# A change to a kernel

A Trainium2 kernel in raw Bass. Each change is traced through the code before it is run; then its result is given, and at the end why.

## The inputs

From the reference program:

~~~python
D_MODEL = 2048
BATCH = 1
SEQ = 256
DEPTH = 2
W_CONV = D_MODEL // 2
HEAD_DIM = 64
N_Q_HEADS = (D_MODEL // 2) // HEAD_DIM
N_KV_HEADS = N_Q_HEADS // 4
GQA_GROUP = N_Q_HEADS // N_KV_HEADS
W_ATT = N_Q_HEADS * HEAD_DIM
W_KV = N_KV_HEADS * HEAD_DIM
W_MIX = W_CONV + W_ATT
IN_SPLITS = [W_CONV, W_CONV, W_CONV, W_ATT, W_KV, W_KV, W_ATT]
W_IN = sum(IN_SPLITS)
CONV_WIDTH = 31
CONV_PAD = CONV_WIDTH // 2
WINDOW = 128
BLK = 128
NUM_BUCKETS = 32
MAX_DISTANCE = 128
PLE_DIM = 256
EPS = 1e-6
NEG = -1e30
DEPTH_2 = 1
D_MIX = D_MODEL
RWKV_HEAD = 64
RWKV_WIDTH = D_MIX // 2
RWKV_HEADS = RWKV_WIDTH // RWKV_HEAD
DECAY_LORA = 64
AAA_LORA = 64
GATE_LORA = 160
GN_EPS = 64e-5
QK_NOPE = 128
QK_ROPE = 64
V_HEAD = 128
MLA_WIDTH = D_MIX - RWKV_WIDTH
MLA_HEADS = MLA_WIDTH // V_HEAD
Q_LORA = 512
KV_LORA = 512
ROPE_THETA = 10000.0
Q_BLOCK = 128
D_FF = 5632
CONV_W = 3
NORM_EPS = 1e-6
NEG_INF = -1e30
D_IN = sum(IN_SPLITS_2)
_drawn_inputs = setup_inputs
def setup_inputs(seed=0):
    out = dict(first_inputs(seed))
    for name, value in second_inputs(seed + 1).items():
        if name != "x":
            out[name + "_2"] = value
    return out
def setup_inputs(seed=0):
    import zlib
    import numpy as np
    out = dict(_drawn_inputs(seed))
    spreads = {}
    factors = {'norm_g': 4.811,
     'conv_b': 3.686,
     'cln_g': 6.134,
     'cln_b': 7.198,
     'sink': 8.0,
     'pe_g': 3.612,
     'rwkv_w2_2': 32.399,
     'rwkv_k_k_2': 15.575,
     'rwkv_gn_w_2': 11.149,
     'rwkv_gn_b_2': 31.183,
     'mla_q_norm_g_2': 8.0,
     'mla_kv_norm_g_2': 5.586,
     'ffn_conv_b_2': 19.193,
     'rwkv_k_a_2': 3.38,
     'ffn_norm_g_2': 5.172}
    for name, (base, spread) in spreads.items():
        noise = np.random.default_rng([zlib.crc32(name.encode()), seed]).standard_normal(out[name].shape)
        drawn = base * np.exp(spread * noise) if base else spread * noise
        out[name] = jnp.asarray(drawn.astype(out[name].dtype))
    for name, factor in factors.items():
        out[name] = (out[name] * factor).astype(out[name].dtype)
    return out
~~~

## The kernel

This version passes the check below. Parts that the changes do not touch are left out, as marked.

~~~python
import numpy as np
from contextlib import ExitStack
import concourse.bass as bass
from concourse import mybir
F32 = mybir.dt.float32
F32R = mybir.dt.float32r
I32 = mybir.dt.int32
ALU = mybir.AluOpType
ACT = mybir.ActivationFunctionType
AX = mybir.AxisListType
P = 128
D = 2048
T = 256
KB = D // P
DEPTH = 2
HEADS, KV_HEADS, DH = 16, 4, 64
TAPS, PAD = 31, 15
BUCKETS, MAX_DIST, WINDOW = 32, 128, 128
CB = 1024 // P
# ... lines 20 to 25 left out
MLA_H, NOPE, ROPE, VH = 8, 128, 64, 128
# ... lines 27 to 29 left out
CH = 32
# ... lines 31 to 35 left out
SHIFTED = 27
# ... lines 37 to 48 left out
    at = 0
# ... lines 50 to 62 left out
        self.sem = ctx.enter_context(nc.semaphore(name))
# ... lines 64 to 70 left out
        now.sem, now.base = self.sem, self.base
# ... lines 72 to 106 left out
def program(nc, xT, pT, weights, params, sinks, rel_bias, lora, positions, consts, onehot, band_mask, masks, inv_freq, table, chunk_mats, out):
    ctx = ExitStack()
    with ctx:
        word = 0
        def place(name, shape, dtype=F32, at=None):
            nonlocal word
            n = int(np.prod(shape[1:]))
            n = (n + 7) // 8 * 8
            if at is None:
                at, word = word, word + n
            assert 4 * (at + n) <= room, (name, at + n, room // 4)
            return nc.alloc_sbuf_tensor_at(name, list(shape), dtype, offset=base + 4 * at)
# ... lines 119 to 126 left out
        ones = place("ones", [P, P])
# ... lines 128 to 135 left out
        t1 = place("t1", [P, T + 8])
# ... lines 137 to 141 left out
        st = place("st", [P, 3, 32])
# ... lines 143 to 146 left out
        ps = ctx.enter_context(nc.psum_tensor("ps", [P, 8, 512], F32))
# ... lines 148 to 154 left out
        hi_done, lo_done, mm_done, ev_done = sig("hi_done"), sig("lo_done"), sig("mm_done"), sig("ev_done")
# ... lines 156 to 163 left out
        def spread(x, n, at=1):
# ... lines 165 to 168 left out
        def sp_unit(sp, u0, j, i=0):
            sp.wait_ge(mm_done.sem, 4 * i + (u0 + j + 1))
            load_unit(sp, u0 + j + RING, None if isinstance(i, int) and i == 0 else 4 * i + (u0 + j + RING))
        def act_split(act, u0, j, i=0):
# ... lines 173 to 175 left out
        def dve_split(v_, u0, j, i=0, width=UNIT):
# ... lines 177 to 180 left out
        def pool_split(pool, u0, j, i=0):
# ... lines 182 to 201 left out
        def act_cross(act, u0, j, i, b, read, bank=None):
# ... lines 203 to 206 left out
        def pe_unit(pe, u0, j, i, op, kb=KB, k0=0, start=True, stop=True, bank=None, need=1, ready=None, wide=False, order=None, free=False, within=None, filler=None):
# ... lines 208 to 228 left out
        def units(eng, u0, n, body, chain=None, per=0, head=0):
# ... lines 230 to 390 left out
        ml, wi, ch, no = {}, {}, {}, {}
# ... lines 392 to 400 left out
        def phase_front(l, u0, op, nxt, ready=None, summed=None):
# ... lines 402 to 404 left out
            probsT, keysT = att_probsT[l % 2], att_keysT[l % 2]
# ... lines 406 to 422 left out
            def _(sp):
                def bias(h):
# ... lines 425 to 449 left out
            def _(act):
                def gate(m):
                    kind, n = SLOTS[m]
                    src = {"glu": t1[:, 0:T], "bz": bz_s[:, n % 3, :], "az": az[:, n % CB, :]}[kind]
# ... lines 454 to 458 left out
                def put_sink(h):
                    dst = sm[:, :, T:T + 1].rearrange("p (e q) o -> p e (q o)", e=2)
                    act.activation(dst, spread(sink[:, 2 * h:2 * h + 2], 2, 2), ACT.Copy).then_inc(fr["sink"].sem, 1)
                def exps(h):
                    s = st[:, h % 3, :]
                    act.wait_ge(*fr["top"](h + 1))
                    act.activation(s[:, 4:8], s[:, 0:4], ACT.Copy, scale=-1.0).then_inc(fr["neg"].sem, 1)
                    act.wait_ge(*fr["neg"](h + 1))
                    for x in range(4):
                        ins = act.activation(sm[:, x, :], sm[:, x, :], ACT.Exp, bias=s[:, 4 + x:5 + x], accum_out=s[:, 12 + x:13 + x])
                    ins.then_inc(fr["exps"].sem, 1)
                    if h + 1 < PAIRS:
                        act.wait_ge(*fr["exps"](h + 1))
                        put_sink(h + 1)
# ... lines 473 to 563 left out
            def _(v):
# ... lines 565 to 571 left out
                def evict(m):
                    kind, n = SLOTS[m]
                    src = ps[:, (u0 + m) % 2, 0:T]
                    if m < 36:
                        v.wait_ge(*read(m + 1))
                        v.wait_ge(ev_done.sem, u0 + m + 2)
                        src = ps[:, 5, T:2 * T]
                        link(v.tensor_tensor(src, ps[:, bank_of(m), 0:T], halves[m % 2][:, 0:T], ALU.add))
                    else:
                        v.wait_ge(mm_done.sem, u0 + m + 1)
                        v.wait_ge(*fr["gate"](GATED.index(m - 1) + 1))
                        src = ps[:, 6, T:2 * T]
# ... lines 584 to 586 left out
                    else:
                        dst = {"glu": t1[:, 0:T], "v": v_s[:, n % 2, :], "k": k_s[:, n % 2, :], "q": q_s[:, n % 2, :], "bz": bz_s[:, n % 3, :],
# ... lines 589 to 591 left out
                def gated(m):
# ... lines 593 to 595 left out
                    dst, src = {"glu": (a_in[:, PAD:PAD + T], t0[:, 0:T]), "bz": (bz_s[:, n % 3, :], bz_s[:, n % 3, :]), "az": (az[:, n, :], az[:, n, :])}[kind]
# ... lines 597 to 623 left out
                def biased(h):
                    s = st[:, h % 3, :]
                    v.wait_ge(*fr["scores"](h + 1))
                    v.wait_ge(*bias_in[h % 2](16 * (h // 2 + 1)))
                    v.wait_ge(*fr["sink"](h + 1))
                    if h:
                        v.wait_ge(*fr["probsT"](h))
                    for e in range(2):
                        rows = bias_t[:, h % 2, e, 0:T]
                        dims = [list(d) for d in rows.ap]
                        both = bass.AP(tensor=rows.tensor, offset=rows.offset + T - 1, ap=[dims[0], [P, 2], [-1, T]])
                        ins = v.scalar_tensor_tensor(sm[:, 2 * e:2 * e + 2, 0:T], ps[:, 2 + e, :].rearrange("p (q t) -> p q t", q=2), DH ** -0.5, both,
                                                     ALU.mult, ALU.add)
                    ins.then_inc(fr["biased"].sem, 1)
                    v.wait_ge(*fr["biased"](h + 1))
                    v.tensor_reduce(s[:, 0:4], sm[:, :, :], axis=AX.X, op=ALU.max).then_inc(fr["top"].sem, 1)
# ... lines 640 to 733 left out
            def _(pe):
                def scores(h):
                    pe.wait_ge(ev_done.sem, u0 + SLOTS.index(("q", h)) + 3)
                    if h == 0:
                        pe.wait_ge(*fr["k_read"](1))
                        pe.wait_ge(*fr["v_read"](1))
                    for qb in range(2):
                        for e in range(2):
                            r = slice(DH * e, DH * e + DH)
                            mm = pe.matmul(ps[:, 2 + e, qb * T:qb * T + T], q_s[r, h % 2, qb * P:qb * P + P], keysT[r, h // 2, :], start=True, stop=True)
                    mm.then_inc(fr["scores"].sem, 1)
# ... lines 745 to 750 left out
                    mm.then_inc(fr["probsT"].sem, 1)
# ... lines 752 to 833 left out
        def residual_step(v, link, c, add, nxt, gain, new, written, summed):
# ... lines 835 to 843 left out
            if nxt is not None and gain is not None:
                link(v.tensor_scalar(nxt[:, c, 0:T], h, gain[:, c, :], None, ALU.mult))
                v.scalar_tensor_tensor(nxt[:, c, T:2 * T], h, gain[:, c, :], nxt[:, c, 0:T].bitcast(F32), ALU.mult, ALU.subtract).then_inc(written.sem, 1)
            elif nxt is not None:
                link(v.tensor_scalar(nxt[:, c, 0:T], h, 1.0, None, ALU.mult))
                v.tensor_tensor(nxt[:, c, T:2 * T], h, nxt[:, c, 0:T].bitcast(F32), ALU.subtract).then_inc(written.sem, 1)
        nx_done = sig("nx_done")
        def phase_residual(u0, op, nxt, gain=None, gated=False, per_block=1, kb=KB, e_gain=None, e_front=None, squares=0, ready=None, flip=0, wide=False, order=None, early=None):
# ... lines 852 to 872 left out
            def _(act):
                def body(j, i, m):
# ... lines 875 to 885 left out
                    if gated:
                        if isinstance(i, int) and m == 0:
                            act.wait_ge(ev_done.sem, u0 + 2)
                        act.wait_ge(added.sem, added.base + 4 * i + j + 1)
                        act.activation(t1[:, 0:T], ps[:, 4 + (u0 + j) % 2, 0:T], ACT.Tanh, scale=0.5).then_inc(ev_done.sem, 1)
                def square(j, i):
# ... lines 892 to 895 left out
                    if squares == 2:
                        act.activation(sq2[:, 0, :], h, ACT.Square)
                        act.activation(sq2[:, 1, :], h, ACT.Square, scale=second_gain[:, c, :]).then_inc(squared.sem, 1)
                    else:
                        act.activation(sq[:, :], h, ACT.Square).then_inc(squared.sem, 1)
                def e_square(j, i, m):
                    body(j, i, m)
                    for x in range(2):
                        n = 8 * i + 2 * j + x if not isinstance(i, int) else 2 * m + x
                        act.activation(e_sq[:, n, :], e_raw[:, n, :], ACT.Square, scale=2.0).then_inc(e_squared.sem, 1)
# ... lines 906 to 918 left out
            def _(v):
# ... lines 920 to 922 left out
                def body(j, i, m):
                    u = u0 + j
                    opened = early is not None and isinstance(i, int)
                    if not isinstance(i, int) or LEAD * opened <= m < NU - LEAD - u0:
                        if gated:
                            v.wait_ge(mm_done.sem, 4 * i + (u + 1))
                            if isinstance(i, int) and m == 0:
                                v.wait_ge(ev_done.sem, u0 + 2)
                            add_halves(v, u % 2, ps[:, 4 + u % 2, 0:T]).then_inc(added.sem, 1)
                        dve_split(v, u0, j, i)
                    if (j + 1) % per_block == 0:
# ... lines 934 to 939 left out
                        if gated:
                            v.wait_ge(ev_done.sem, 4 * i + (u + 3))
                            link(v.scalar_tensor_tensor(t2[:, 0:T], t1[:, 0:T], 1.0, e_raw[:, c, :], ALU.add, ALU.mult))
                            residual_step(v, link, c, t2[:, 0:T], nxt, gain, new, written, summed)
                        elif wide and not (last4 and m == n_units - 1):
# ... lines 945 to 947 left out
                            v.memset(small[:, 1:2], 0.0).then_inc(ev_done.sem, per_block)
                            residual_step(v, link, c, t2[:, 0:T], nxt, gain, new, written, summed)
                        else:
                            v.wait_ge(mm_done.sem, 4 * i + (u + 1))
                            residual_step(v, link, c, ps[:, ((u + flip * per_block) // per_block) % 2, 0:T], nxt, gain, new, written, summed)
                            v.memset(small[:, 1:2], 0.0).then_inc(ev_done.sem, per_block)
# ... lines 954 to 1014 left out
        second = area + 2 * KB * T
# ... lines 1016 to 1019 left out
        latent = uS[:, SHIFTED:IN2_UNITS, :]
        slot_block = [24, 25, 26] + [x + n for n in range(RW_B) for x in (8, 0, 16)] + list(range(SHIFTED, IN2_UNITS))
        a_gate = place("a_gate", [P, RW_B, T], at=area)
        kk = place("kk", [P, RW_B, T], at=area + 8 * T)
        bonus = place("bonus", [P, RW_B, T], at=area + 16 * T)
        inst = place("inst", [P, CH * CH], at=area + 24 * T)
        sol = place("sol", [P, CH, CH], at=area + 28 * T)
        lower = place("lower", [P, 32, P], at=area + 24 * T)
        c_q = place("c_q", [P, 4, 2 * T], F32R, at=second)
        sqm_q = place("sqm_q", [P, 4, T], at=second)
        vM = place("vM", [P, 2, 1024], at=second + 8 * T)
        qT = place("qT", [P, 12, T], at=second + 16 * T)
        cosT = place("cosT", [P, T], at=second + 28 * T)
        sinT = place("sinT", [P, T], at=second + 29 * T)
        causal = place("causal", [P, 3, P], at=second + 30 * T)
        kT = place("kT", [P, 8, T], at=arena + SHIFTED * T)
# ... lines 1036 to 1039 left out
        swapped = place("swapped", [P, 5, T], at=spare)
        spare2 = spare + 8 * T
        pc = place("pc", [P, RW_B, NCH], at=spare2)
        cols = place("cols", [P, 64], at=spare2 + 64)
        reset = place("reset", [P, T], at=spare2 + 128)
        e_neg = place("e_neg", [P, T], at=spare2 + 384)
        k_mix = place("k_mix", [P, 2, T], at=area + 24 * T)
        e_pos = place("e_pos", [P, NCH, CH + 1], at=spare2 + 896)
        inv_sb = place("inv_sb", [P, 8], at=spare2 + 1328)
        sqm_kv = place("sqm_kv", [P, 4, T], at=spare2 + 128)
        rsm = place("rsm", [P, T], at=spare2 + 128)
        k_pad = place("k_pad", [P, 2, T], at=spare2 + 384)
        turns = place("turns", [P, T], at=spare2 + 896)
        pos_i = place("pos_i", [P, T], I32, at=word_rows + T)
        ang = sq
        rs1 = place("rs1", [P, T], at=area + 23 * T)
        decay, cs, k_sq, k_inv, rk = t1, t2, t3, ssq, sq
# ... lines 1057 to 1063 stand in the diff
        for bits in (6, 15, 24):
            c = np.floor(rest * 2.0 ** bits) / 2.0 ** bits
            parts.append(float(c))
# ... lines 1067 to 1069 left out
        def phase_mix(u0, op, ready, summed):
# ... lines 1071 to 1080 left out
            def _(sp):
# ... lines 1082 to 1084 left out
                for j in range(IN2_UNITS + UP_UNITS):
# ... lines 1086 to 1091 left out
                    if j == 29:
                        sp.wait_ge(*mx["low_out"](64))
                        sp.dma_start(inst[:, :], chunk_mats.rearrange("i s t -> i (s t)")).then_inc(mx["inst_in"].sem, 16)
                        sp.dma_start(pos_i[:, :], positions.to_broadcast([P, T])).then_inc(mx["rope_in"].sem, 16)
                        sp.dma_start(inv_sb[:, 0:2], inv_freq).then_inc(mx["rope_in"].sem, 16)
# ... lines 1097 to 1099 left out
                    if j == IN2_UNITS - 1:
                        for x in (0, 2):
                            sp.dma_start(causal[:, x, :], masks[:, 4, :]).then_inc(mx["causal_in"].sem, 16)
            @stage.scalar
            def _(act):
                def lora_read(n):
# ... lines 1106 to 1110 left out
                    act.activation(decay[:, 0:T], ps[:, 2, 0:T], ACT.Tanh, scale=0.5, bias=cols[:, n:n + 1])
                    act.activation(a_gate[:, n, :], ps[:, 7, 0:T], ACT.Tanh, scale=0.5, bias=cols[:, 8 + n:9 + n]).then_inc(mx["lora_t"].sem, 1)
                    act.wait_ge(*mx["lora_t"](n + 1))
                    act.activation(k_mix[:, n % 2, :], a_gate[:, n, :], ACT.Identity, scale=cols[:, 16 + n:17 + n], bias=cols[:, 24 + n:25 + n])
                def key_square(n):
# ... lines 1116 to 1118 left out
                    act.activation(k_sq[:, 0:T], k_[:, n, :], ACT.Square, scale=par_of("k_k")[:, n:n + 1]).then_inc(mx["sqr"].sem, 1)
                def decays(n):
# ... lines 1121 to 1123 left out
                    act.activation(e_pos[:, :, 1:CH + 1], cs[:, 0:T].rearrange("p (c t) -> p c t", t=CH), ACT.Exp)
                    act.activation(e_neg[:, :], cs[:, 0:T], ACT.Exp, scale=-1.0).then_inc(mx["exps"].sem, 1)
                def key_scale(n):
# ... lines 1127 to 1129 left out
                    act.activation(k_inv[:, :], k_inv[:, :], ACT.Exp, scale=-0.5).then_inc(mx["inv"].sem, 1)
# ... lines 1131 to 1133 left out
                def highs(x):
                    for c in range(4):
                        act.wait_ge(*mx["lat_n"](4 * x + c + 1))
                        act.activation((c_kv, c_q)[x][:, c, 0:T], latent[:, 4 * x + c, :], ACT.Copy).then_inc(mx["lat_hi"].sem, 1)
                def evict_block(m, b):
# ... lines 1139 to 1141 left out
                    if m in (1, 2):
                        dst, src = vM[:, b, 512 * (m - 1):512 * m], ps[:, bank, :]
                    else:
                        dst = {0: kT, 3: kT, 4: qT, 5: qT, 6: qT}[m][:, {0: 0, 3: 4, 4: 8, 5: 0, 6: 4}[m] + b, :]
                        src = ps[:, bank, 0:T]
                    act.activation(dst, src, ACT.Copy).then_inc(blk_ev.sem, 1)
# ... lines 1148 to 1154 left out
                def swap_halves(a):
                    o = 32 * (a ^ 1)
                    if a >= 2:
                        act.activation(swapped[32 * a:32 * a + 32, 4, :], uS[o:o + 32, 26, :], ACT.Copy)
                    act.activation(swapped[32 * a:32 * a + 32, 0:4, :], qT[o:o + 32, 8:12, :], ACT.Copy).then_inc(mx["swap"].sem, 1)
                for j in range(IN2_UNITS):
                    act_split(act, u0, j)
                    n, part = (j - 3) // 3, (j - 3) % 3
                    if j == 0:
                        act.wait_ge(*stat[1](1))
                        act.activation(sq[:, :], sq[:, :], ACT.Sqrt).then_inc(stat[2].sem, 1)
                        act.wait_ge(*mx["ms1"](1))
                        act.activation(rs1[:, :], rs1[:, :], ACT.Sqrt).then_inc(mx["rt1"].sem, 1)
# ... lines 1168 to 1177 left out
                    if j == SHIFTED:
                        act.activation(g0, g0, ACT.Tanh, scale=0.5)
                        act.activation(g1[0:32, :], g1[0:32, :], ACT.Tanh, scale=0.5).then_inc(mx["g"].sem, 1)
                    if j == 31:
                        act.wait_ge(ev_done.sem, u0 + 30 + 3)
                        act.wait_ge(*mx["ready"](RW_B))
                        act.activation(sqm_kv[:, :, :], latent[:, 0:4, :], ACT.Square).then_inc(mx["lat_sq"].sem, 1)
                    if j == 30:
                        act.wait_ge(*mx["inst_in"](16))
                        for x in range(2):
                            ins = act.activation(ps[:, 6 + x, :], inst[:, 512 * x:512 * x + 512], ACT.Copy)
                        ins.then_inc(mx["inst_ps"].sem, 1)
                    if j == 33:
# ... lines 1191 to 1200 stand in the diff
                evict(1)
                highs(1)
                act_split(act, u0, IN2_UNITS + 2)
                act.wait_ge(*mx["angle"](1))
                act.activation(sinT[:, :], ang[:, :], ACT.Sin)
                act.activation(cosT[:, :], ang[:, :], ACT.Sin, scale=0.5).then_inc(mx["sincos"].sem, 1)
# ... lines 1207 to 1211 left out
                act.wait_ge(mm_done.sem, last + 5)
                act.wait_ge(*blk_ev(16))
                swap_halves(2)
                evict_block(5, 0)
                swap_halves(3)
# ... lines 1217 to 1234 stand in the diff
                        for c in range(4):
                            pool.wait_ge(*mx["lat_hi"](5 + c))
                            pool.tensor_tensor(c_q[:, c, T:2 * T], latent[:, 4 + c, :], c_q[:, c, 0:T].bitcast(F32), ALU.subtract).then_inc(mx["lat_lo"].sem, 1)
# ... lines 1238 to 1241 left out
            def _(v):
# ... lines 1243 to 1254 left out
                def both_roots():
# ... lines 1256 to 1258 left out
                    v.tensor_scalar(rs1[:, :], ps[:, 7, 0:T], 1.0 / D, EPS, ALU.mult, ALU.add).then_inc(mx["ms1"].sem, 1)
# ... lines 1260 to 1264 left out
                def shifted(j):
                    u, c = u0 + j, slot_block[j]
                    v.wait_ge(mm_done.sem, u + 1)
# ... lines 1268 to 1270 left out
                    v.scalar_tensor_tensor(ps[:, 6, 0:T], ps[:, bank_of(j), 0:T], cols[:, 32 + c:33 + c], rs[:, :], ALU.mult, ALU.mult).then_inc(ev_done.sem, 1)
                    v.wait_ge(*mx["prev"](j + 1))
                    v.wait_ge(ev_done.sem, u + 3)
                    v.scalar_tensor_tensor(uS[:, c, :], t0[:, 0:T], mu[:, c, :], ps[:, 6, 0:T], ALU.mult, ALU.add).then_inc(mx["got"].sem, 1)
                def direct(j):
                    u = u0 + j
                    v.wait_ge(mm_done.sem, u + 1)
                    v.tensor_tensor(uS[:, slot_block[j], :], ps[:, u % 2, 0:T], rs[:, :], ALU.mult).then_inc(ev_done.sem, 1)
# ... lines 1279 to 1289 left out
                def keys(n):
# ... lines 1291 to 1297 left out
                    v.wait_ge(*mx["exps"](n + 1))
# ... lines 1299 to 1307 left out
                def lower_of(n):
# ... lines 1309 to 1311 left out
                    for c in range(4):
                        rows = slice(CH * c, CH * c + CH)
                        src = ps[rows, 4:6, 0:T].rearrange("p h (s t) -> p h s t", s=2)[:, :, :, CH * c:CH * c + CH]
                        dst = compact[rows, 4 * n:4 * n + 4, :].rearrange("p (s h) t -> p h s t", h=2)
                        mask = spread(spread(msk[rows, 0, CH * c:CH * c + CH], 2), 2)
                        ins = v.tensor_tensor(dst, src, mask, ALU.mult)
                    ins.then_inc(mx["low_got"].sem, 1)
                def solve(a, b):
                    for t in range(a, b):
# ... lines 1321 to 1323 left out
                        dst = sol[:, 0:rows, t + 1:CH]
                        ins = v.tensor_tensor(dst, p3, dst, ALU.add)
# ... lines 1326 to 1329 left out
                def mean_square(x):
                    b, o = (2, 0) if x == 0 else (lat_bank[0], 0)
                    v.wait_ge(*mx["lat_mm"](x + 1))
# ... lines 1333 to 1335 left out
                def latents(x):
# ... lines 1337 to 1340 left out
                    for c in range(4):
                        src = latent[:, 4 * x + c, :]
                        v.scalar_tensor_tensor(src, src, gains[x][:, c:c + 1], ps[:, b, T:2 * T], ALU.mult, ALU.mult).then_inc(mx["lat_n"].sem, 1)
                def lows(x):
                    for c in range(4):
                        v.wait_ge(*mx["lat_hi"](4 * x + c + 1))
                        dst = (c_kv, c_q)[x]
                        v.tensor_tensor(dst[:, c, T:2 * T], latent[:, 4 * x + c, :], dst[:, c, 0:T].bitcast(F32), ALU.subtract).then_inc(mx["lat_lo"].sem, 1)
                for j in range(SHIFTED):
# ... lines 1350 to 1355 left out
                    if j == 0:
                        v.wait_ge(*mx["rt1"](1))
# ... lines 1358 to 1405 left out
                dve_split(v, u0, 34)
                direct(34)
                dve_split(v, u0, 35)
                solve(12, 14)
                v.wait_ge(mm_done.sem, last + 1)
                v.memset(causal[:, 1, :], 0.0)
                v.memset(k_pad[:, :, :], 0.0).then_inc(mx["padded"].sem, 1)
                v.wait_ge(*mx["rope_in"](32))
                link(v.tensor_copy(ang[:, :], pos_i[:, :]))
                link(v.tensor_scalar(ang[:, :], ang[:, :], inv_sb[:, 0:1], None, ALU.mult))
                link(v.tensor_scalar(turns[:, :], ang[:, :], 1.0 / two_pi, 12582912.0, ALU.mult, ALU.add))
                link(v.tensor_scalar(turns[:, :], turns[:, :], 12582912.0, None, ALU.subtract))
                for c in parts:
                    link(v.scalar_tensor_tensor(ang[:, :], turns[:, :], -c, ang[:, :], ALU.mult, ALU.add))
                v.tensor_scalar(ang[:, :], ang[:, :], float(np.float32(3.1415925)), -float(np.float32(3.1415925)), ALU.min, ALU.max).then_inc(mx["angle"].sem, 1)
                mean_square(1)
                solve(14, 16)
                latents(1)
                solve(16, CH - 1)
                v.wait_ge(*mx["sincos"](1))
# ... lines 1426 to 1439 stand in the diff
            @stage.tensor
            def _(pe):
                def lora_of(n):
# ... lines 1443 to 1459 left out
                def lower_pe(n):
# ... lines 1461 to 1465 left out
                        for h in range(2):
                            r = slice(DH * h, DH * h + DH)
                            mm = pe.matmul(ps[:, 4 + h, sc * P:sc * P + P], a_gate[r, n, t], kk[r, n, t], start=True, stop=True)
# ... lines 1469 to 1478 stand in the diff
                    pe.matmul(ps[:, 7, T:2 * T], ones[:, :], ssq2[:, 1, :], start=True, stop=True).then_inc(stat[0].sem, 1)
                for j in range(IN2_UNITS):
# ... lines 1481 to 1496 left out
                dummy = last % 2
                for m in range(UP_UNITS):
# ... lines 1499 to 1505 left out
                    for b in range(up_blocks[m]):
                        if n >= 3:
                            pe.wait_ge(*blk_ev(n - 2))
# ... lines 1509 to 1516 left out
                        else:
                            for k in range(4):
# ... lines 1519 to 1529 stand in the diff
        def head_sums(pe, src, h):
            for b in range(2):
                mm = pe.matmul(ps[:, 5 + b, :], head_ones[:, :], src[:, 4 * b:4 * b + 4, h * P:h * P + P], start=True, stop=True)
# ... lines 1533 to 1536 left out
            v.wait_ge(*rw_p(2 * h + 1))
            v.scalar_tensor_tensor(half(kk, h), sums, -1.0 / DH, half(kk, h), ALU.mult, ALU.add).then_inc(no["centred"].sem, 1)
        rw_a, rw_v, rw_p = sig("rwkv_a"), sig("rwkv_v"), sig("rwkv_p")
# ... lines 1540 to 1547 stand in the diff
                pool.wait_ge(mm_done.sem, u_next)
                pool.memset(lower[:, 16:32, :], 0.0).then_inc(mx["cleared"].sem, 1)
            @stage.sync
            def _(sp):
                sp.wait_ge(*mx["cleared"](1))
                for c in range(4):
                    sp.dma_start(lower[32 * c:32 * c + 32, :, 32 * c:32 * c + 32],
# ... lines 1555 to 1575 stand in the diff
                    if n < MLA_H:
                        pe.wait_ge(*ml["normed"](n + 1))
                        if n >= 2:
                            pe.wait_ge(*ml["probsT_read"](n - 1))
                        for x in range(3):
                            mm = pe.transpose(ps[:, 4 + n % 2, x * P:x * P + P], smm[:, n % 2, x, :], ident[:, :])
                        mm.then_inc(ml["probsT"].sem, 1)
                    if n == MLA_H:
                        following.running(pe)
                    if n >= 1:
                        h = n - 1
                        pe.wait_ge(*ml["probsT_read"](h + 1))
                        if h >= 2:
                            pe.wait_ge(*ml["stored"](h - 1))
                        for x, (q, k) in enumerate(((0, 0), (1, 0), (1, 1))):
                            mm = pe.matmul(ps[:, 6 + h % 2, q * P:q * P + P], vM[:, k, h * P:h * P + P], pTm[:, h % 2, x, :], start=k == 0, stop=k == q)
# ... lines 1592 to 1609 stand in the diff
                    act.activation(pTm[:, h % 2, :, :], ps[:, 4 + h % 2, 0:3 * P].rearrange("p (x k) -> p x k", x=3), ACT.Copy).then_inc(ml["probsT_read"].sem, 1)
                    if h:
                        store(h - 1)
                store(MLA_H - 1)
# ... lines 1614 to 1639 stand in the diff
            return stage
        chunk_ends = place("chunk_ends", [P, RW_B, 2, 2, P], at=second + 8 * T)
        stage0 = arena + 27 * T
# ... lines 1643 to 1646 left out
        def phase_within(u_next, op):
            items = [(pair, sc) for pair in range(RW_B) for sc in range(2)]
            stage = Stage()
            def transposed(pe, n):
# ... lines 1651 to 1655 left out
                for x, src in enumerate((kk[:, pair, t], v_[:, pair, t], chunk_ends[:, pair, sc, 0, :], chunk_ends[:, pair, sc, 1, :])):
                    mm = pe.transpose(ps[:, 2, x * P:x * P + P], src, ident[:, :])
                mm.then_inc(wi["tok"].sem, 1)
            def scores(pe, n):
                pair, sc = items[n]
                t = slice(sc * P, sc * P + P)
                if n:
                    pe.wait_ge(*wi["masked"](n))
                for x, (w, y) in enumerate(((a_gate, r_), (k_, kk), (k_, r_))):
                    for h in range(2):
                        r = slice(DH * h, DH * h + DH)
                        mm = pe.matmul(ps[:, 3 + h, x * P:x * P + P], w[r, pair, t], y[r, pair, t], start=True, stop=True)
                mm.then_inc(wi["sc"].sem, 1)
# ... lines 1669 to 1674 left out
            def first_products(pe):
                pe.wait_ge(*ml["biased"](MLA_H))
                transposed(pe, 0)
                scores(pe, 0)
            def running(pe):
                pe.wait_ge(hi_done.sem, u_next + 1)
                keep_running(pe, u_next, 3, 0)
            def first_mask(v):
                v.wait_ge(*ml["probsT"](MLA_H))
# ... lines 1684 to 1686 left out
            def _(pool):
                for pair in range(RW_B):
                    if pair < 2:
                        pool.wait_ge(*ml["outT"]((MLA_H // 2, MLA_H)[pair]))
                    factor = spread(pc[:, pair, :], CH, 2).rearrange("p (s c) t -> p s c t", s=2)
                    for x, src in enumerate((a_gate, k_)):
                        ins = pool.tensor_tensor(chunk_ends[:, pair, :, x, :].rearrange("p s (c t) -> p s c t", t=CH),
                                                 src[:, pair, :].rearrange("p (s c t) -> p s c t", s=2, t=CH), factor, ALU.mult)
                    ins.then_inc(wi["ends"].sem, 1)
                for j in range(LEAD):
                    pool_split(pool, u_next - LEAD, j)
                pool.wait_ge(*ch["mla_hi"](1))
                pool.tensor_tensor(op[:, 12:16, T:2 * T], y_mla[:, 4:8, :], op[:, 12:16, 0:T].bitcast(F32), ALU.subtract).then_inc(ch["mla_lo"].sem, 1)
            @stage.tensor
            def _(pe):
                pe.wait_ge(*mx["sol_in"](64))
                for n, (pair, sc) in enumerate(items):
                    y, more = n % 2, n + 1 < len(items)
                    if n == 0:
                        keep_running(pe, u_next, 2, 0)
# ... lines 1707 to 1715 left out
                    else:
                        keep_running(pe, u_next, 2, 2)
# ... lines 1718 to 1721 left out
                    if more:
                        scores(pe, n + 1)
                    else:
                        keep_running(pe, u_next, 2, 2)
# ... lines 1726 to 1734 left out
                    for half in range(2):
                        if n:
                            pe.wait_ge(*wi["mn_read"](2 * n - 1 + half))
                        elif half == 0:
                            pe.wait_ge(*ml["stored"](MLA_H))
# ... lines 1740 to 1748 left out
            def _(act):
                def tokens_read(n):
# ... lines 1751 to 1755 left out
                    act.activation(tokA[:, y, :, 0:DH], ps[:, 2, 0:P].rearrange("p (h d) -> p h d", h=2), ACT.Copy)
                    act.activation(tokV[:, y, :], ps[:, 2, P:2 * P], ACT.Copy)
                    act.activation(chunk_ends[:, pair, sc, :, :], ps[:, 2, 2 * P:4 * P].rearrange("p (x d) -> p x d", x=2), ACT.Copy).then_inc(wi["tok_read"].sem, 1)
                def step_out(n):
                    pair, sc = items[n]
                    act.wait_ge(*wi["mn_read"](2 * n + 2))
                    act.activation(step_n[:, pair, sc, :, :], held[:, :, :], ACT.Copy).then_inc(wi["held"].sem, 1)
                tokens_read(0)
                for n, (pair, sc) in enumerate(items):
                    y = n % 2
                    act.wait_ge(*wi["G"](n + 1))
                    act.activation(tokA[:, y, :, DH:P], ps[:, 5, 0:P].rearrange("p (h d) -> p h d", h=2), ACT.Copy).then_inc(wi["G_read"].sem, 1)
# ... lines 1768 to 1770 left out
                    act.activation(aq[:, y, :, :], ps[:, 5, P:3 * P].rearrange("p (h d) -> p h d", h=2), ACT.Copy).then_inc(wi["aq_read"].sem, 1)
                    if n + 1 < len(items):
                        tokens_read(n + 1)
                    if n == 4:
                        act.wait_ge(*ml["stored"](MLA_H))
                        act.activation(op[:, 12:16, 0:T], y_mla[:, 4:8, :], ACT.Copy).then_inc(ch["mla_hi"].sem, 1)
# ... lines 1777 to 1808 left out
        def phase_chain(u_next, op):
# ... lines 1810 to 1841 left out
            def _(pe):
                def gates(x):
# ... lines 1844 to 1848 left out
                    for n in (2 * x, 2 * x + 1):
                        dst = ps[:, x % 2, (n % 2) * T:(n % 2) * T + T]
# ... lines 1851 to 1884 left out
            def _(v):
# ... lines 1886 to 1888 left out
                for c in range(1, NCH):
# ... lines 1890 to 1894 left out
                    dst = kk[:, :, c * CH:c * CH + CH]
# ... lines 1896 to 1964 left out
        def phase_ffn_up(u0, blocks, c0, op, ready=None, summed=None):
# ... lines 1966 to 2101 left out
    at = 0
# ... lines 2103 to 2206 left out
~~~

## The check

Each version is built for the chip and then run in the instruction-level simulator with its race detector on. The run must end, and the outputs must be finite and agree with the reference within bounds. A version can fail by a data race, a semaphore race, a deadlock, NaN or inf, wrong values, a read of memory that it has not written, or a refusal by the build. The simulator fills memory that was never written with NaN and refuses most reads of bytes that still belong to an earlier tile. The race detector takes semaphore waits and drains, with what follows from them, as order. Queue order serves between TensorE's matmuls and transposes, except in the row-tile case below; on another engine it does not order a compute instruction's write after an earlier compute instruction's read, whatever the distance. It also counts as data races, when nothing orders them, two engines on one PSUM bank and 32-partition quadrant, reads included; two matmuls from different row tiles of one tiling mode into one bank and quadrant; and two Pool instructions in which different Q7 cores both read or both write the same 16 partitions, the cores being counted from each operand's start partition. A wait on an engine's compute instruction covers its earlier compute instructions. Most reads of SBUF or PSUM bytes last written under another tensor's name are refused, padding included.

## Change 1, to the kernel above

~~~diff
--- before.py
+++ after.py
@@ -1057,7 +1057,7 @@
         mx = {n: sig("mix_" + n) for n in ("lora_in", "mask_in", "prev", "got", "wa", "g", "lora_mm", "lora_t", "sqr", "cs", "exps", "sums", "top", "ln",
                                           "inv", "rk", "ready", "low_mm", "low_got", "low_out", "inst_in", "inst_ps", "solved", "sol_out", "cleared",
                                           "sol_in", "lat_sq", "lat_mm", "lat_ms", "lat_rt", "lat_rs", "lat_n", "lat_hi", "lat_lo",
-                                          "ms1", "rt1", "rope_in", "causal_in", "angle", "sincos", "swap", "k_rope", "padded")}
+                                          "ms1", "rt1", "rope_in", "causal_in", "angle", "sincos", "lat_fold", "swap", "k_rope", "q_rope", "padded")}
         blk_mm, blk_ev = sig("blk_mm"), sig("blk_ev")
         two_pi = 2 * np.pi
         parts, rest = [], two_pi
@@ -1191,10 +1191,12 @@
                         act.wait_ge(*mx["low_out"](64))
                         root(0)
                         highs(0)
+                        act.wait_ge(ev_done.sem, u0 + 32 + 3)
+                        act.activation(sqm_q[:, 0:2, :], latent[:, 4:6, :], ACT.Square).then_inc(mx["lat_sq"].sem, 1)
                 act_split(act, u0, IN2_UNITS)
                 act.wait_ge(mm_done.sem, last + 1)
                 act.wait_ge(ev_done.sem, last + 3)
-                act.activation(sqm_q[:, :, :], latent[:, 4:8, :], ACT.Square).then_inc(mx["lat_sq"].sem, 1)
+                act.activation(sqm_q[:, 2:4, :], latent[:, 6:8, :], ACT.Square).then_inc(mx["lat_sq"].sem, 1)
                 evict(0)
                 act_split(act, u0, IN2_UNITS + 1)
                 root(1)
@@ -1217,18 +1219,26 @@
                 evict_block(5, 1)
                 act_split(act, u0, IN2_UNITS + 5)
                 evict_block(5, 2)
-                swap_halves(0)
                 evict_block(5, 3)
-                swap_halves(1)
+                act.wait_ge(*mx["k_rope"](1))
+                act.activation(k_pad[0:64, 0, :], k_pad[64:128, 1, :], ACT.Copy)
                 evict_block(6, 0)
                 evict_block(6, 1)
                 act_split(act, u0, IN2_UNITS + 6)
                 evict_block(6, 2)
-                act.wait_ge(*mx["k_rope"](1))
-                act.activation(k_pad[0:64, 0, :], k_pad[64:128, 1, :], ACT.Copy)
+                head_exps(act, 0)
                 evict_block(6, 3)
             @stage.gpsimd
             def _(pool):
+                pool.wait_ge(*mx["lat_sq"](1))
+                pool.tensor_tensor(sqm_kv[:, 0:2, :], sqm_kv[:, 0:2, :], sqm_kv[:, 2:4, :], ALU.add).then_inc(mx["lat_fold"].sem, 1)
+                pool.wait_ge(*mx["lat_fold"](1))
+                pool.tensor_tensor(sqm_kv[:, 0, :], sqm_kv[:, 0, :], sqm_kv[:, 1, :], ALU.add).then_inc(mx["lat_fold"].sem, 1)
+                for c in (0, 2):
+                    pool.wait_ge(*mx["lat_sq"](2 + c // 2))
+                    pool.tensor_tensor(sqm_q[:, c, :], sqm_q[:, c, :], sqm_q[:, c + 1, :], ALU.add).then_inc(mx["lat_fold"].sem, 1)
+                pool.wait_ge(*mx["lat_fold"](4))
+                pool.tensor_tensor(sqm_q[:, 0, :], sqm_q[:, 0, :], sqm_q[:, 2, :], ALU.add).then_inc(mx["lat_fold"].sem, 1)
                 pool.wait_ge(lo_done.sem, last + 4)
                 for m in range(3, UP_UNITS):
                     if m == 4:
@@ -1426,14 +1436,19 @@
                 link(v.tensor_tensor(cosT[:, :], cosT[:, :], cosT[:, :], ALU.mult))
                 link(v.tensor_scalar(cosT[:, :], cosT[:, :], -2.0, 1.0, ALU.mult, ALU.add))
                 link(v.tensor_scalar(sinT[:, :], sinT[:, :], inv_sb[:, 1:2], None, ALU.mult))
+                v.wait_ge(*blk_ev(16))
+                for a in range(2):
+                    link(v.tensor_copy(swapped[32 * a:32 * a + 32, 0:4, :], qT[32 * (a ^ 1):32 * (a ^ 1) + 32, 8:12, :]))
                 v.wait_ge(*mx["swap"](2))
                 link(v.tensor_tensor(kpe, kpe, cosT[64:128, :], ALU.mult))
                 link(v.tensor_tensor(swapped[64:128, 4, :], swapped[64:128, 4, :], sinT[64:128, :], ALU.mult))
                 v.tensor_tensor(k_pad[64:128, 1, :], kpe, swapped[64:128, 4, :], ALU.add).then_inc(mx["k_rope"].sem, 1)
-                v.wait_ge(*mx["swap"](4))
                 link(v.tensor_tensor(qT[:, 8:12, :], qT[:, 8:12, :], spread(cosT[:, :], 4), ALU.mult))
                 link(v.tensor_tensor(swapped[:, 0:4, :], swapped[:, 0:4, :], spread(sinT[:, :], 4), ALU.mult))
-                link(v.tensor_tensor(qT[:, 8:12, :], qT[:, 8:12, :], swapped[:, 0:4, :], ALU.add))
+                v.tensor_tensor(qT[:, 8:12, :], qT[:, 8:12, :], swapped[:, 0:4, :], ALU.add).then_inc(mx["q_rope"].sem, 1)
+                v.wait_ge(*mx["causal_in"](32))
+                head_biased(v, link, 0)
+                head_biased(v, link, 1)
                 v.wait_ge(*blk_ev(24))
                 v.memset(small[:, 1:2], 0.0).then_inc(ev_done.sem, UP_UNITS)
                 link.end()
@@ -1469,10 +1484,8 @@
                     mm.then_inc(mx["low_mm"].sem, 1)
                 def latent_sums(x):
                     b, src = (2, sqm_kv) if x == 0 else (lat_bank[0], sqm_q)
-                    pe.wait_ge(*mx["lat_sq"](x + 1))
-                    for c in range(4):
-                        mm = pe.matmul(ps[:, b, 0:T], ones[:, :], src[:, c, :], start=c == 0, stop=c == 3)
-                    mm.then_inc(mx["lat_mm"].sem, 1)
+                    pe.wait_ge(*mx["lat_fold"](2 + 3 * x))
+                    pe.matmul(ps[:, b, 0:T], ones[:, :], src[:, 0, :], start=True, stop=True).then_inc(mx["lat_mm"].sem, 1)
                 def root_sums():
                     pe.wait_ge(*summed(KB))
                     pe.matmul(ps[:, 7, 0:T], ones[:, :], ssq2[:, 0, :], start=True, stop=True)
@@ -1519,11 +1532,16 @@
                                 mm = products(pe, u, ps[:, bank, 0:T], (4 * b + k) * P, c_kv if m < 4 else c_q, k, k == 0, k == 3)
                         mm.then_inc(blk_mm.sem, 1)
                         n += 1
-                        if m == 0 and b == 1:
+                        if m == 0 and b == 2:
                             latent_sums(1)
+                        if m == 6 and b == 2:
+                            pe.wait_ge(*mx["q_rope"](1))
+                            pe.wait_ge(*blk_ev(22))
+                            head_scores(pe, 0)
+                            head_scores(pe, 1)
                     if m == 0:
                         pe.wait_ge(ev_done.sem, last + 3)
-                    pe.matmul(ps[:, dummy, 0:1], ones[:, :], ones[:, 0:1], start=True, stop=True).then_inc(mm_done.sem, 1)
+                    pe.matmul(ps[:, dummy if m < 4 else 0, 0:1], ones[:, :], ones[:, 0:1], start=True, stop=True).then_inc(mm_done.sem, 1)
             return stage
         def half(x, h):
             return x[:, :, h * P:h * P + P]
@@ -1540,8 +1558,31 @@
         smm = place("smm", [P, 2, 3, P], at=word_rows)
         pTm = place("pTm", [P, 2, 3, P], at=word_rows + 3 * T)
         y_mla = place("y_mla", [P, MLA_H, T], at=spare)
+        scale = (NOPE + ROPE) ** -0.5
+        def head_scores(pe, h):
+            if h >= 3:
+                pe.wait_ge(*ml["biased"](h - 2))
+            for qb in range(2):
+                n = P + P * qb
+                dst = ps[:, 1 + h % 3, P * qb:P * qb + n]
+                pe.matmul(dst, qT[:, h, P * qb:P * qb + P], kT[:, h, 0:n], start=True, stop=False)
+                mm = pe.matmul(dst, qT[:, 8 + h // 2, P * qb:P * qb + P], k_pad[:, h % 2, 0:n], start=False, stop=True)
+            mm.then_inc(ml["scores"].sem, 1)
+        def head_biased(v, link, h):
+            s = st[:, h % 3, :]
+            v.wait_ge(*ml["scores"](h + 1))
+            if h >= 2:
+                v.wait_ge(*ml["probsT"](h - 1))
+            link(v.scalar_tensor_tensor(smm[:, h % 2, :, :], ps[:, 1 + h % 3, 0:3 * P].rearrange("p (x k) -> p x k", x=3), -scale,
+                                        causal[:, :, :], ALU.mult, ALU.subtract))
+            v.tensor_reduce(s[:, 4:5], smm[:, h % 2, 0, :], axis=AX.X, op=ALU.min)
+            v.tensor_reduce(s[:, 5:6], smm[:, h % 2, 1:3, :].rearrange("p x k -> p (x k)"), axis=AX.X, op=ALU.min).then_inc(ml["biased"].sem, 1)
+        def head_exps(act, h):
+            s = st[:, h % 3, :]
+            act.wait_ge(*ml["biased"](h + 1))
+            act.activation(smm[:, h % 2, 0, :], smm[:, h % 2, 0, :], ACT.Exp, scale=-1.0, bias=s[:, 4:5], accum_out=s[:, 8:9])
+            act.activation(smm[:, h % 2, 1:3, :], smm[:, h % 2, 1:3, :], ACT.Exp, scale=-1.0, bias=s[:, 5:6], accum_out=s[:, 9:10]).then_inc(ml["exps"].sem, 1)
         def phase_mla(u_next, following):
-            scale = (NOPE + ROPE) ** -0.5
             stage = Stage()
             @stage.gpsimd
             def _(pool):
@@ -1555,21 +1596,12 @@
                                  chunk_mats[32 * c:32 * c + 32, :, :].rearrange("i s t -> s i t")).then_inc(mx["sol_in"].sem, 16)
             @stage.tensor
             def _(pe):
-                def scores(h):
-                    if h >= 3:
-                        pe.wait_ge(*ml["biased"](h - 2))
-                    for qb in range(2):
-                        n = P + P * qb
-                        dst = ps[:, 1 + h % 3, P * qb:P * qb + n]
-                        pe.matmul(dst, qT[:, h, P * qb:P * qb + P], kT[:, h, 0:n], start=True, stop=False)
-                        mm = pe.matmul(dst, qT[:, 8 + h // 2, P * qb:P * qb + P], k_pad[:, h % 2, 0:n], start=False, stop=True)
-                    mm.then_inc(ml["scores"].sem, 1)
-                pe.wait_ge(ev_done.sem, u_next + 2)
-                scores(0)
-                scores(1)
+                pe.wait_ge(*blk_ev(23))
                 for n in range(MLA_H + 1):
                     if n + 2 < MLA_H:
-                        scores(n + 2)
+                        head_scores(pe, n + 2)
+                    if n == 0:
+                        pe.wait_ge(ev_done.sem, u_next + 2)
                     if n == MLA_H - 1:
                         pe.wait_ge(*ml["probsT_read"](n))
                         following.first_products(pe)
@@ -1592,18 +1624,12 @@
                         mm.then_inc(ml["outT"].sem, 1)
             @stage.scalar
             def _(act):
-                def exps(h):
-                    s = st[:, h % 3, :]
-                    act.wait_ge(*ml["biased"](h + 1))
-                    act.activation(smm[:, h % 2, 0, :], smm[:, h % 2, 0, :], ACT.Exp, scale=-1.0, bias=s[:, 4:5], accum_out=s[:, 8:9])
-                    act.activation(smm[:, h % 2, 1:3, :], smm[:, h % 2, 1:3, :], ACT.Exp, scale=-1.0, bias=s[:, 5:6], accum_out=s[:, 9:10]).then_inc(ml["exps"].sem, 1)
                 def store(h):
                     act.wait_ge(*ml["outT"](h + 1))
                     act.activation(y_mla[:, h, :], ps[:, 6 + h % 2, 0:T], ACT.Copy).then_inc(ml["stored"].sem, 1)
-                exps(0)
                 for h in range(MLA_H):
                     if h + 1 < MLA_H:
-                        exps(h + 1)
+                        head_exps(act, h + 1)
                     act.wait_ge(*ml["probsT"](h + 1))
                     if h >= 2:
                         act.wait_ge(*ml["outT"](h - 1))
@@ -1614,26 +1640,15 @@
             @stage.vector
             def _(v):
                 link = dve_chain.start(v)
-                def biased(h):
-                    s = st[:, h % 3, :]
-                    v.wait_ge(*ml["scores"](h + 1))
-                    if h >= 2:
-                        v.wait_ge(*ml["probsT"](h - 1))
-                    link(v.scalar_tensor_tensor(smm[:, h % 2, :, :], ps[:, 1 + h % 3, 0:3 * P].rearrange("p (x k) -> p x k", x=3), -scale,
-                                                causal[:, :, :], ALU.mult, ALU.subtract))
-                    v.tensor_reduce(s[:, 4:5], smm[:, h % 2, 0, :], axis=AX.X, op=ALU.min)
-                    v.tensor_reduce(s[:, 5:6], smm[:, h % 2, 1:3, :].rearrange("p x k -> p (x k)"), axis=AX.X, op=ALU.min).then_inc(ml["biased"].sem, 1)
                 def finished(h):
                     s = st[:, h % 3, :]
                     v.wait_ge(*ml["exps"](h + 1))
                     link(v.reciprocal(s[:, 10:12], s[:, 8:10]))
                     v.tensor_scalar(smm[:, h % 2, 0, :], smm[:, h % 2, 0, :], s[:, 10:11], None, ALU.mult)
                     v.tensor_scalar(smm[:, h % 2, 1:3, :], smm[:, h % 2, 1:3, :], s[:, 11:12], None, ALU.mult).then_inc(ml["normed"].sem, 1)
-                v.wait_ge(*mx["causal_in"](32))
-                biased(0)
                 for n in range(MLA_H):
-                    if n + 1 < MLA_H:
-                        biased(n + 1)
+                    if 2 <= n + 1 < MLA_H:
+                        head_biased(v, link, n + 1)
                     finished(n)
                 following.first_mask(v)
                 link.end()
~~~

### Trace

1. Hunks in the diff's order.
 - `mx` gains `lat_fold` and `q_rope`.
 - ACT at `j == 33` squares `latent[:, 4:6]` into `sqm_q[:, 0:2]`. After the loop only `2:4` is left.
 - ACT's tail loses `swap_halves(0)` and `(1)`, moves the `k_pad` copy earlier, and gains `head_exps(act, 0)` before `evict_block(6, 3)`.
 - Pool gains five adds that fold `sqm_kv` and `sqm_q`.
 - DVE copies two row groups into `swapped`, signals `q_rope`, and runs `head_biased` 0 and 1.
 - `latent_sums` becomes one matmul on slice 0. Its second call moves from `b == 1` to `b == 2`.
 - PE runs `head_scores` 0 and 1 inside `m == 6`. The dummy goes to bank 0 from `m = 4`.
 - The head helpers move out, and `phase_mla` drops its first calls.

2. Counts in phase_mix. `slot_block` has 3 + 24 + 8 = 35 entries, so `IN2_UNITS` = 35, with units 0 to 34. `direct(34)` leaves ev_done at u0+37, which is the `last + 3` awaited, so `last` = u0+34. The new wait `u0 + 32 + 3` = u0+35 is met by `direct(32)`. `latent[:, 4:6]` is units 31 and 32, so the data it squares exist.

3. Who owns the bytes of `sqm_q[:, 0:2]`? `sqm_q` sits at `second`, and the new write covers words second to second+2T. `second = area + 2 * KB * T` is one split operand (16 blocks of 2T) past `area`. While the input units run, `a_gate` (area), `k_mix` (area+24T) and `inst` (area+24T) are written, so `op`, the moving operand, cannot be in `area`. In `phase_within`, `chunk_ends` takes second+8T to second+24T, while `op[:, 12:16]` is written beside it. Blocks 12 to 15 of an operand at `second` begin at exactly +24T. The other tensors at `second` also wait for the units: SP's `causal` DMA at `j == IN2_UNITS - 1` follows the `sp_unit` wait for mm_done u0+35, and DVE's `causal` memset stands after `mm_done.sem, last + 1`. The line that places `op` is left out, but these lines point to `second`. The new write then covers block 0, high and low halves.

4. Does anything order unit 34's reads before the new write? The old square waited for `mm_done.sem, last + 1`, all 35 units. The new one waits for `direct(32)`, hence mm_done u0+33: units 0 to 32. Units 33 and 34 still stream `op`, with `kb=KB` and `k0=0` by default. ACT's other waits there are `low_out(64)`, `root(0)` and `highs(0)`. The last two hang on `lat_mm(1)`, that is `latent_sums(0)` on PE. Its place in the PE loop is left out. DVE's `latents(0)` comes before `direct(34)`, since the printed tail after it holds only `latents(1)`. The chain therefore needs no evicted unit 34, but cannot exclude one already multiplied. Only a `latent_sums(0)` issued after unit 34 would close this. No printed wait does.

5. Could ACT's own splits hold PE back? `pool_split(pool, u_next - LEAD, j)` shows that a split runs LEAD units ahead, so unit 34 may already have its weights when ACT is at j = 33. Its reads and the square can be in flight together. Step 4 stays open.

6. Fold counts. For kv, `lat_sq(1)` gives fold 1, then fold 2, and `latent_sums(0)` waits for 2 + 0. For q, `lat_sq(2)` gives 3, `lat_sq(3)` gives 4, and the last add gives 5 = 2 + 3·1. Each add that reads a Pool result waits for its semaphore. The Trainium skill's GPSIMD page says that Pool program order does not order the cores, and these waits supply the order. All operands are SBUF and start at partition 0.

7. Reuse of `sqm_kv` (spare2+128 to +1152) by `rsm`, `k_pad` and `turns`: DVE reaches them behind `lat_mm(1)`, which follows both folds. `highs(1)` writes `c_q` over `sqm_q` behind `lat_n`, behind `lat_mm(2)`. Both are closed.

8. Rope. Blocks number 4+2+2+4 = 12 before m = 4 and 16 after it, so `blk_ev(16)` covers `qT[:, 8:12]`. `swap` now counts only `swap_halves(2)` and `(3)`, which matches `swap(2)`. DVE's copies write rows 0 to 63 and are linked; ACT writes rows 64 to 127. The multiplies follow both. ACT's `k_pad` copy awaits `k_rope`, which needs of ACT only work already issued.

9. Could the tail deadlock? PE after block 22 waits for `q_rope` and `blk_ev(22)`, and ACT reaches 22 with `evict_block(6, 1)`. `head_exps(act, 0)` awaits `biased(1)`, which needs `scores(1)`, which needs no later eviction. `evict_block(6, 3)` comes after it and PE does not wait for that first. `blk_ev(22)` also covers the earlier `k_pad` copy, an earlier ACT instruction. No cycle.

10. Banks and names. `head_scores` 0 and 1 write banks 1 and 2, and head 2 writes bank 3 after `blk_ev(23)`. The dummies leave for bank 0. The rotation of the block banks is left out. `pos_i` at word_rows+T lies inside `smm`; its reader is an earlier, linked DVE instruction, and `head_biased` writes `smm` before it is read. `causal` is behind `causal_in(32)` and the DVE memset.

11. Forecast: the folds, rope and head hand-offs close. The early square does not. Its ACT write at `second` has no printed order against the matmuls of units 33 and 34 on the operand that the layout puts there, so a data race is the likeliest first report. The unseen place of `latent_sums(0)` is what could still make it pass. A refused read under another name would be the neighbouring form.

Verdict before the run: it fails with a data race (chance of passing: 32 in 100).

### Result

The version failed with a data race.

~~~text
RaceCondition: Single-core race (core 0)
WRITE(sqm_q_109) without proper synchronization with prior op READ(opB_70) which is PE instruction #7045, but this WRITE is only synchronized with PE instructions through #6994.
Prior Instruction I-16528 :  PE Matmult out=[dt.float32@ps_set:[[4096, 128], [1, 256]]] in=[dt.float32r@opB_70_set:[[8192, 128], [1, 256]], dt.float32r@low_50_set+4096:[[8192, 128], [1, 128]]] start_tensor_calc=False stop_tensor_calc=False tile_size=(128, 128) tile_position=(0, 0) 
Current Instruction I-2709 : ACT Activation wait:S[ev_done]>=191 out=[dt.float32@sqm_q_109_set:[[1024, 128], [1, 512]]] in=[dt.float32@uS_101_set+7936:[[8960, 128], [1, 512]], 0, 1, 0] func=ActivationFunctionType.Square  update:S[mix_lat_sq]++1
~~~

## Trying a fix

Steps 3 and 4 found it: the ACT Square writing `sqm_q` words 0 to 511 waits only for ev_done 191, while PE #7045 still reads `opB`, synchronized through #6994. A repair must put `last + 1` before both squares; moving the first one avoids stalling ACT inside the loop.

~~~diff
--- before.py
+++ after.py
@@ -1192,8 +1192,8 @@
                         root(0)
                         highs(0)
-                        act.wait_ge(ev_done.sem, u0 + 32 + 3)
-                        act.activation(sqm_q[:, 0:2, :], latent[:, 4:6, :], ACT.Square).then_inc(mx["lat_sq"].sem, 1)
                 act_split(act, u0, IN2_UNITS)
                 act.wait_ge(mm_done.sem, last + 1)
+                act.wait_ge(ev_done.sem, u0 + 32 + 3)
+                act.activation(sqm_q[:, 0:2, :], latent[:, 4:6, :], ACT.Square).then_inc(mx["lat_sq"].sem, 1)
                 act.wait_ge(ev_done.sem, last + 3)
                 act.activation(sqm_q[:, 2:4, :], latent[:, 6:8, :], ACT.Square).then_inc(mx["lat_sq"].sem, 1)
~~~

Both squares now follow the last read of the operand by all 35 units. The first still needs no eviction of unit 34, and the `lat_sq` counts 2 and 3 and the five folds stay as they were. The moved square adds no wait that PE needs answered for unit 34, so a deadlock is unlikely. The remaining risk is a fault hidden until now in the tail, where the block banks rotate on lines left out. Chance of passing: 77 in 100.

The patched version passed the check.

The run confirms that `last + 1` before the first square closes the race; it was not run on a chip. This is a cure. It gives up the overlap with units 33 and 34; the square stays split in two, and the first part still does not wait for `direct(34)`. "A repair must put `last + 1` before both squares" is too strong: the second square already had it, and a first square written to bytes off the operand needs none.

## Why change 1 failed

The check orders an ACT write after an earlier PE read by semaphore waits and drains, with what follows from them, across all tensors placed on the same bytes. Before the change one square behind `mm_done.sem, last + 1` kept that order. The matmul named writes bank 0, and 190 is even, so it is unit 34.

A chip could be harmed: the Trainium skill calls unsynchronised access to one memory by independent engines a real hazard, and squares could replace operand block 0 under unit 33 or 34.

The trace in hindsight. Steps 3 and 4 hold and decided it: the operand at `second` was inferred from the layout, since the line placing it is left out. The source offset 7936 = 31 · 256 agrees with `latent[:, 4:6]` at units 31 and 32. The open doubt of step 4, where `latent_sums(0)` stands, is settled: no unseen order closed the race. Step 5 rested on a LEAD inferred from another phase, and did not carry the verdict. Two details are off without effect: step 9 puts PE's waits after block 22, but `m == 6`, `b == 2` is the 23rd block; and step 10 has the dummies leave for bank 0, but with u0 = 156 `last` is 190, so `dummy` was already 0. The folds, rope, banks and head hand-offs of steps 6 to 10 stand unchanged in the patched version, so step 10's left-out bank rotation raised no failure.

To carry over. When a write into an aliased buffer is moved earlier, check that its waits, directly or through what they follow from, still cover every earlier reader and writer of the bytes under their other name: an eviction count for one unit says nothing of later units that still stream the same operand.
